# A change to a kernel

A Trainium2 kernel in raw Bass. Each change is traced through the code before it is run; then its result is given, and at the end why.

## The inputs

From the reference program:

~~~python
D_MODEL = 1024
BATCH = 1
SEQ = 512
DEPTH = 1
DA_HEADS = 8
DA_DH = 64
DA_QK = DA_HEADS * 2 * DA_DH
DA_V = DA_HEADS * 2 * DA_DH
DA_QBLOCK = 128
ROPE_THETA = 10000.0
GDN_HEADS = 8
GDN_DK = 128
GDN_DV = 128
GDN_QK = GDN_HEADS * GDN_DK
GDN_VW = GDN_HEADS * GDN_DV
GDN_CONV_DIM = 2 * GDN_QK + GDN_VW
CONV_K = 5
GDN_CHUNK = 64
N_EXPERTS = 16
EXPERT_FF = 2048
CAP_FACTOR = 2
NORM_EPS = 1e-6
IN_WIDTH = 2 * DA_QK + DA_V + GDN_CONV_DIM + GDN_VW + 4 * GDN_HEADS + 2 * D_MODEL
CHUNK = 64
Q_BLOCK = 128
A_HEADS = 4
A_HEAD_DIM = 128
A_WIDTH = A_HEADS * A_HEAD_DIM
A_KV_RANK = 128
IDX_HEADS = 8
IDX_DIM = 64
TOPK_MAX = 256
B_HEADS = 4
B_KEY_DIM = 128
B_VAL_DIM = 128
B_WIDTH = B_HEADS * B_VAL_DIM
B_FORGET = B_HEADS * B_KEY_DIM
D_MIX = A_WIDTH + B_WIDTH
REL_BUCKETS = 32
REL_MAX_DIST = 256
DEEPNORM_ALPHA = (2.0 * DEPTH) ** 0.25
DEEPNORM_BETA = (8.0 * DEPTH) ** -0.25
LN_EPS = 1e-5
RMS_EPS = 1e-6
D_IN_PROJ = int(sum(n for _, n in _SPLITS))
def setup_inputs(seed=0):
    out = dict(first_inputs(seed))
    for name, value in second_inputs(seed + 1).items():
        if name != "x":
            out[name + "_2"] = value
    return out
def setup_inputs(seed=0):
    import zlib
    import numpy as np
    out = dict(_drawn_inputs(seed))
    spreads = {}
    factors = {'gdn_norm_w': 5.323,
     'lambda_q1': 5.717,
     'lambda_k1': 8.0,
     'subln_w': 4.576,
     'norm2_w': 4.173,
     'norm_f_w': 2.734,
     'w_uk_2': 3.175,
     'kv_norm_g_2': 8.0,
     'rel_bias_2': 8.0,
     'lb_logits_2': 4.594,
     'hgrn_norm_g_2': 5.81,
     'ln_b_2': 2.87}
    for name, (base, spread) in spreads.items():
        noise = np.random.default_rng([zlib.crc32(name.encode()), seed]).standard_normal(out[name].shape)
        drawn = base * np.exp(spread * noise) if base else spread * noise
        out[name] = __import__('jax').numpy.asarray(drawn.astype(out[name].dtype))
    for name, factor in factors.items():
        out[name] = (out[name] * factor).astype(out[name].dtype)
    return out
~~~

## The kernel

This version passes the check below. Parts that the changes do not touch are left out, as marked.

~~~python
import math
from contextlib import ExitStack
import numpy as np
import concourse.bass as bass
from concourse import mybir
F32 = mybir.dt.float32
ALU = mybir.AluOpType
ACT = mybir.ActivationFunctionType
AX = mybir.AxisListType.X
P = 128
S = 512
NT = S // P
D = 1024
KD = D // P
HEADS = 8
# ... lines 16 to 20 left out
CAP = 2 * S // NE
# ... lines 22 to 25 left out
LEVELS = [1, 2, 4, 8, 16, 32, 64]
NL = len(LEVELS)
TOPK = 128
BIG = 3.0e38
# ... lines 30 to 37 stand in the diff
T_COS = T_ROT + P
T_SIN = T_COS + S
T_BUCKET = T_SIN + S
T_ALL = T_BUCKET + REL
def shape_table():
    i, j = np.arange(P)[:, None], np.arange(P)[None, :]
    t = np.zeros((P, T_ALL), np.float32)
    t[:, T_ID:T_ID + P] = i == j
    t[:, T_ONE:T_ONE + P] = 1.0
    t[:, T_LE:T_LE + P] = i <= j
# ... lines 48 to 55 stand in the diff
        for m in range(32):
            rot[b + m + 32, b + m] = -1.0
            rot[b + m, b + m + 32] = 1.0
    t[:, T_ROT:T_ROT + P] = rot
    inv = np.float32(10000.0) ** (-np.arange(0, 64, 2, dtype=np.float32) / np.float32(64))
    ang = np.arange(S, dtype=np.float32)[None, :] * inv[np.arange(P) % 32][:, None]
    t[:, T_COS:T_COS + S] = np.cos(ang)
    t[:, T_SIN:T_SIN + S] = np.sin(ang)
    rel = np.arange(REL) - 511
    n = np.abs(rel)
    nf = np.maximum(n, 1).astype(np.float32)
    large = 8 + (np.log(nf / np.float32(8)) / np.float32(math.log(256 / 8)) * np.float32(8)).astype(np.int32)
    bucket = np.where(rel > 0, 16, 0) + np.where(n < 8, n, np.minimum(large, 15))
# ... lines 69 to 83 left out
def build(nc, io):
    ctx = ExitStack()
    counts = {}
    with ctx:
# ... lines 88 to 100 left out
            cleared.extend(spent)
            spent.clear()
# ... lines 103 to 109 stand in the diff
        HT = sb("HT", KD * S)
        SL = [sb(f"SL{i}", SLAB) for i in range(4)]
        R12 = sb("R12", 2 * SLAB)
        R = [None, R12[:, 0:SLAB], R12[:, SLAB:2 * SLAB]] + [sb(f"R{i}", SLAB) for i in range(3, 7)]
        wab_ = sb("wab", KD * 32)
        small = sb("small", 1100)
        x3 = X[:, :].rearrange("p (t d) -> p t d", t=NT)
        hT = HT[:, :].rearrange("p (k s) -> p k s", k=KD)
        at = [0]
        def take(n):
            at[0] += n
            assert at[0] <= 1100
            return small[:, at[0] - n:at[0]]
# ... lines 123 to 129 left out
        gg = take(64)
        beta = take(64)
        eG = take(64)
        G = take(64)
        nbeG = take(64)
        decs = take(64)
        gl = take(64)
# ... lines 137 to 145 left out
        def A():
# ... lines 147 to 170 left out
        rows = R[6]
# ... lines 172 to 174 left out
        with nc.Block() as block:
            @block.sync
            def _(sp):
                for t in range(NT):
                    sp.dma_start(x3[:, t, :], io["x"][0, t * P:(t + 1) * P, :]).then_inc(tile_in[t], 16)
                sp.dma_start(tab[:, :], io["table"][:, 0:T_KEEP]).then_inc(tab_in, 16)
# ... lines 181 to 185 left out
            def _(act):
                a = A()
                conv_rows = io["conv_w"][0].rearrange("t (c p) -> (t c) p", p=P)
                act.dma_start(rows[0:120, 0:P], conv_rows).then_inc(rows_in, 16)
                at_row = 0
                for name, n in (("norm1_w", 8), ("norm2_w", 8), ("subln_w", 1), ("gdn_norm_w", 1),
# ... lines 192 to 194 left out
                    act.dma_start(rows[at_row:at_row + n, P:2 * P], src).then_inc(rows_in, 16)
                    at_row += n
                for i, name in enumerate(("lambda_q1", "lambda_k1", "lambda_q2", "lambda_k2")):
                    act.dma_start(lamrow[:, i, :], io[name].to_broadcast([P, 64])).then_inc(bc_in, 16)
                for i, name in enumerate(("a_log_fwd", "a_log_bwd", "dt_bias_fwd", "dt_bias_bwd")):
                    act.dma_start(al[:, 8 * i:8 * i + 8], io[name].to_broadcast([P, 8])).then_inc(bc_in, 16)
# ... lines 201 to 232 left out
            def _(pe):
# ... lines 234 to 236 left out
                pe.transpose(PS[7][:, 0:30], rows[0:30, P:2 * P], ident[0:30, 0:30]).then_inc(vec_t, 1)
# ... lines 238 to 488 left out
        gk = R[2][:, :].rearrange("p (h s) -> p h s", h=HEADS)
# ... lines 490 to 499 left out
        FAR = [u for u in SEQ if u >= NEAR]
        AT = {u: n for n, u in enumerate(FAR)}
# ... lines 502 to 508 left out
        with nc.Block() as block:
            @block.tensor
            def _(pe):
# ... lines 512 to 542 left out
                for p in range(NC3 + 2):
                    if 1 <= p <= NC3 and SEQ[p - 1] in NTH:
                        sums(SEQ[p - 1])
                    if p == 2:
# ... lines 547 to 550 left out
                        pe.matmul(PS[7][:, 0:64], ones, gg, start=True, stop=True).then_inc(pre["cum_done"], 1)
# ... lines 552 to 598 left out
            def _(dve):
                v = V()
                tt, stt = nc.vector.tensor_tensor, nc.vector.scalar_tensor_tensor
                def convolve(p):
                    u = SEQ[p]
                    x_ = raw_of(u)
                    if u in AT:
                        dve.wait_ge(p3_done, AT[u] + 1)
                    if p >= 3:
                        if SEQ[p - 3] in NTH:
                            dve.wait_ge(qk_norm, NTH[SEQ[p - 3]] + 1)
                        else:
                            dve.wait_ge(tr3, AT[SEQ[p - 3]] + 1)
# ... lines 612 to 622 left out
                for p in range(NC3 + 1):
# ... lines 624 to 631 left out
                    if p == 0:
                        for d in range(2):
                            v(nc.vector.tensor_scalar(cut[d], (tri_le, tri_ge)[d], BIG, -BIG, ALU.mult, ALU.add))
                        dve.wait_ge(pre["sp_ready"], 1)
                        v(stt(sa, sa, 0.0, sb_, ALU.max, ALU.add))
                        v(nc.vector.tensor_scalar(beta, beta, 1.0, None, ALU.add))
                        v(nc.vector.reciprocal(beta, beta))
                        v(stt(v16(gg), v16(sa), -1.0, al[:, 0:16].unsqueeze(1).to_broadcast([P, NT, 16]),
                              ALU.mult, ALU.mult), pre["g_ready"])
                    if p == 2:
                        dve.wait_ge(pre["cum_done"], 1)
                        v(nc.vector.tensor_copy(G, PS[6][:, 0:64]))
                        v(tt(decs, PS[7][:, 0:64], G, ALU.subtract), pre["G_ready"])
                    if p == 4:
                        dve.wait_ge(pre["sp_ready"], 2)
                        v(stt(nbeG, eG, -1.0, beta, ALU.mult, ALU.mult), pre["pre_ready"])
# ... lines 648 to 650 left out
        names = ("AT", "A", "X", "PM", "RR", "BV", "XT0", "XT1", "QK0", "QK1", "QD0", "QD1")
        bufs = [dict(zip(names, places[d * len(names):])) for d in range(2)]
# ... lines 653 to 659 stand in the diff
        E4 = {n: sem("d_" + n) for n in names}
# ... lines 661 to 666 stand in the diff
        def chunk(s, d):
            return s if d == 0 else NT - 1 - s
        def each(n):
            s, hg = PAIRS[n]
            for d in range(2):
                B = bufs[d]
                yield 2 * n + d, d, chunk(s, d), [hg * 4 + i for i in range(4)], B, {k: B[k + str(n % 2)] for k in ("XT", "QK", "QD")}
        def flat(ap):
            return ap.rearrange("p h n -> p (h n)")
        def bank(d, i):
            return PS[4 * d + i]
        def part(ps, i):
            return ps[:, i * P:(i + 1) * P]
        zs = R[5][:, :].rearrange("p (h s) -> p h s", h=HEADS)
        mT = R[6][:, :].rearrange("p (k s) -> p k s", k=KD)
        piece = [X[:, i * 1024:(i + 1) * 1024].rearrange("p (k n) -> p k n", k=KD) for i in range(2)]
# ... lines 683 to 686 left out
        piece_in = [sem(f"piece_in{i}") for i in range(2)]
        def extra(n, i):
# ... lines 689 to 695 stand in the diff
                for m, (kind, j) in enumerate(EXTRA):
                    if m >= 2:
# ... lines 698 to 704 left out
                sp.wait_ge(E4["BT_ready"], 2 * (NL - 2) * (len(PAIRS) - 1) + 2)
                load_slab(sp, 4, w_in[:, GATE_G:GATE_G + 512], 512)
# ... lines 707 to 724 stand in the diff
                    m = extra(n, i)
# ... lines 726 to 738 stand in the diff
                    m_.then_inc(E4["ex_done"], 1)
                def emptied(n, i):
                    m = extra(n, i)
                    if m is not None:
                        pe.wait_ge(E4["ex_out"], m + 1)
                        if EXTRA[m][0] != "attn":
                            pe.wait_ge(E4["ex_dve"], m + 1 - KD)
                def turn_A(n):
                    for q, d, c, heads, B, W in each(n):
                        pe.wait_ge(E4["A_ready"], q + 1)
                        for i in range(4):
# ... lines 750 to 794 stand in the diff
                def scan_v(n):
                    for q, d, c, heads, B, W in each(n):
                        pe.wait_ge(E4["rr_ready"], q + 1)
                        pe.wait_ge(E4["XL_ready"], q + 1)
                        for i in range(4):
                            m = pe.matmul(part(bank(d, 3), i), W["XT"][:, i, :], B["RR"][:, i, :], start=True, stop=True)
                        m.then_inc(E4["vn_done"], 1)
                def scan_o(n):
                    for q, d, c, heads, B, W in each(n):
                        pe.wait_ge(E4["vn_ready"], q + 1)
                        for i, h in enumerate(heads):
                            pe.matmul(part(bank(d, 3), i), B["RR"][:, i, :], W["QK"][:, i, :], start=True, stop=False)
                            m = pe.matmul(part(bank(d, 3), i), St[:, d * 8 + h, :], W["QD"][:, i, :], start=False, stop=True)
                        m.then_inc(E4["o_done"], 1)
                def scan_s(n):
                    for q, d, c, heads, B, W in each(n):
                        pe.wait_ge(E4["o_ready"], q + 1)
                        pe.wait_ge(E4["vs_ready"], q + 1)
# ... lines 813 to 822 stand in the diff
                    if inv:
                        turn_A(n)
                    if scan:
                        scan_v(n - 1)
                    more(n, 1)
# ... lines 828 to 839 stand in the diff
                nc.scalar.preload_act_table_set("exp_and_others")
                def copy_out(wait, n, dst, src, done):
                    act.wait_ge(wait, n)
                    a(nc.scalar.activation(flat(dst), src[:, :], ACT.Copy), done)
                def more(n, i):
                    m = extra(n, i)
                    if m is None:
                        return
                    kind, j = EXTRA[m]
                    act.wait_ge(E4["ex_done"], m + 1)
                    if kind == "attn":
                        a(nc.scalar.activation(mT[:, j, :], extra_bank(i)[:, :], ACT.Copy, scale=0.5), E4["ex_out"])
                    else:
                        if kind == "z":
                            act.wait_ge(E4["ex_dve"], j + 1)
# ... lines 855 to 878 stand in the diff
                    more(n, 1)
                    more(n, 2)
                    if n < len(PAIRS):
                        for l in range(1, NL):
                            evac_P(n, l)
            @block.gpsimd
# ... lines 885 to 907 stand in the diff
                    if n < len(PAIRS):
# ... lines 909 to 915 stand in the diff
                tt = nc.vector.tensor_tensor
                f4 = lambda ap: ap.rearrange("p (h n) -> p h n", h=4)
                def more(n, i):
                    m = extra(n, i)
                    if m is None or EXTRA[m][0] == "attn":
                        return
                    kind, j = EXTRA[m]
                    dve.wait_ge(E4["ex_out"], m + 1)
                    if kind == "gate":
# ... lines 925 to 980 stand in the diff
        spent.extend([proj_done, raw_ready, rot_done, rope_done, slab_used, va_evac, score_done, max_ready,
                      exp_done, pd_ready, pT_done, pT_ready, pv_done, oT_evac, rstd2, sq_ready, ss_done, norm_done,
# ... lines 983 to 1013 left out
        PER = 12
        DOWN = (0, 2, 1, 3)
# ... lines 1016 to 1021 left out
        def load2(eng, i):
            name, c0 = PROJ2[i]
            if name == "misc":
                dst = SL[i % 2][:, 0:KD * MISC].rearrange("p (k n) -> p k n", k=KD)
                for to, c, n in ((0, A_CKV, P), (P, A_IK, 64), (P + 64, A_IK, 64), (2 * P, A_IW, 8)):
                    eng.dma_start(dst[:, :, to:to + n], w2[:, c:c + n].rearrange("(k p) n -> p k n", p=P)).then_inc(slab_in[i % 2], 16)
# ... lines 1028 to 1032 left out
        def expert_slab(eng, r):
            x, part = r // PER, r % PER
            if part < 8:
                w, rows, f0 = (w_gate, w_up)[part // 4], 256, part % 4 * 256
            else:
                w, rows, f0 = w_down, 512, DOWN[part - 8] * 512
            src = w[x, f0:f0 + rows, :].rearrange("(p k) n -> p (k n)", p=P)
            eng.dma_start(RING[r % NR][:, :], src).then_inc(ring_in[r % NR], 16)
        with nc.Block() as block:
            @block.sync
            def _(sp):
# ... lines 1044 to 1049 left out
                for r in range(NE * PER):
                    if r == 0:
                        sp.wait_ge(p5, KD)
                    elif r == 2:
                        sp.wait_ge(p5, 2 * KD)
                        sp.dma_start(n2row, io["norm2_w"].to_broadcast([P, D])).then_inc(E6["n2"], 16)
# ... lines 1056 to 1067 left out
            def _(pe):
# ... lines 1069 to 1186 left out
                for q in range(NPAIR):
# ... lines 1188 to 1213 left out
                    for n in range(2 * NT):
# ... lines 1215 to 1217 left out
                        pe.matmul(OB[half][:, :], STc[:, t, :], YP[:, half * 512:(half + 1) * 512], start=True, stop=True)\
                          .then_inc(E7["o_done"], 1)
            @block.scalar
            def _(act):
# ... lines 1222 to 1249 left out
                def gathered(q, hf):
                    act.wait_ge(E7["xg"], 2 * q + hf + 1)
                    nc.scalar.activation(XC[q % 2][:, 4 * hf:4 * hf + 4, :], OB[hf][:, :].rearrange("p (k n) -> p k n", k=4),
                                         ACT.Copy).then_inc(E7["xc"], 1)
# ... lines 1254 to 1266 left out
            def _(dve):
# ... lines 1268 to 1312 left out
                for q in range(NPAIR):
                    for e in range(2):
# ... lines 1315 to 1322 left out
                        rows = slice(e * CAP, (e + 1) * CAP)
                        nc.vector.tensor_copy(YP[rows, 0:512], DB[0:CAP, :])
                        nc.vector.tensor_copy(YP[rows, 512:1024], DB[CAP:P, :]).then_inc(E7["y"], 1)
# ... lines 1326 to 1328 left out
                    for n in range(2 * NT):
                        t, half = n // 2, n % 2
                        xs = x3[:, t, half * 512:(half + 1) * 512]
                        dve.wait_ge(E7["o_done"], 8 * q + n + 1)
                        tt(xs, xs, OB[half][:, :], ALU.add).then_inc(E7["o_free"], 1)
        spent.extend([p5, gate5, merge5, m5, out5, *E4.values(), *E6.values(), *E7.values()])
        clear_spent()
# ... lines 1336 to 1342 stand in the diff
        with nc.Block() as block:
            @block.sync
            def _(sp):
                sp.dma_start(nfrow, io["norm_f_w"].unsqueeze(0).to_broadcast([P, D])).then_inc(E8["nf"], 16)
                sp.dma_start(kvrow, io["kv_norm_g_2"].to_broadcast([P, P])).then_inc(E8["misc"], 16)
                sp.dma_start(w_uk, io["w_uk_2"][0].rearrange("h d r -> d h r")).then_inc(E8["misc"], 16)
# ... lines 1349 to 1351 left out
            def _(act):
                a = A()
# ... lines 1354 to 1357 left out
                for k in range(KD):
                    act.wait_ge(E8["t_done"], k + 1)
                    a(nc.scalar.activation(hT[:, k, :], PS[k % 4][:, :], ACT.Copy), E8["t_evac"])
# ... lines 1361 to 1424 left out
        with nc.Block() as block:
# ... lines 1426 to 1446 left out
            def _(pool):
# ... lines 1448 to 1458 left out
                pool.wait_ge(E12["Q"], NL)
# ... lines 1460 to 1463 left out
            def _(pe):
# ... lines 1465 to 1499 left out
                def turn_keys():
                    pe.wait_ge(E12["kd"], 1)
                    pe.wait_ge(E12["sc"], S_AT[NL - 1] + 2)
# ... lines 1503 to 1508 left out
                def scan(c):
                    if c == 0:
                        pe.wait_ge(E12["te"], 4)
                        pe.wait_ge(E12["qe"], 1)
                        pe.wait_ge(E12["sc"], S_AT[NL] + 2)
# ... lines 1514 to 1540 left out
                def q_lat(h):
# ... lines 1542 to 1547 left out
                    pe.matmul(PS[5 - h % 2][:, :], w_uk[:, h, :], aqT[:, h, :], start=True, stop=True).then_inc(E9["ql"], 1)
# ... lines 1549 to 1590 left out
            def _(act):
# ... lines 1592 to 1602 left out
                for n, (i, name, j) in enumerate(UNITS):
# ... lines 1604 to 1644 left out
                    if n == LEVEL0 + NL:
                        act.wait_ge(E12["s"], S_AT[NL - 1] + 2)
                        a(cp(FB[0], bb, ACT.Exp), E12["e"])
                        a(cp(eL, c16(bb)[:, :, P - 1], ACT.Exp), E12["el"])
                        act.wait_ge(E12["diff"], NL + 1)
# ... lines 1650 to 1675 left out
            def _(dve):
# ... lines 1677 to 1702 left out
                def add(i):
# ... lines 1704 to 1737 left out
                def scan(c):
# ... lines 1739 to 1743 left out
                    for h in range(4):
                        ps = PS[4 + c % 2][:, h * P:(h + 1) * P]
                        sem_ = E12["S"] if h == 3 else None
                        if c == 0:
                            v(nc.vector.tensor_copy(Sb[:, h, :], ps), sem_)
                        else:
                            v(stt(Sb[:, h, :], Sb[:, h, :], eL[:, 4 * h + c:4 * h + c + 1], ps, ALU.mult, ALU.add), sem_)
# ... lines 1751 to 1889 left out
        E13 = {n: sem("l_" + n) for n in ("rows", "y", "x", "sum", "nm", "var", "out", "st")}
        with nc.Block() as block:
            @block.sync
            def _(sp):
                sp.dma_start(lgrow, io["ln_g_2"].to_broadcast([P, D])).then_inc(E13["rows"], 16)
                sp.dma_start(lbrow, io["ln_b_2"].to_broadcast([P, D])).then_inc(E13["rows"], 16)
# ... lines 1896 to 1920 left out
            def _(dve):
                v = V()
                dve.wait_ge(E13["rows"], 32)
# ... lines 1924 to 1952 left out
~~~

## The check

Each version is built for the chip and then run in the instruction-level simulator with its race detector on. The run must end, and the outputs must be finite and agree with the reference within bounds. A version can fail by a data race, a semaphore race, a deadlock, NaN or inf, wrong values, a read of memory that it has not written, or a refusal by the build. The simulator fills memory that was never written with NaN and refuses most reads of bytes that still belong to an earlier tile.

## Change 1, to the kernel above

~~~diff
--- before.py
+++ after.py
@@ -30,8 +30,8 @@
 STRUCK = 3.2e38
 ALPHA = 2.0 ** 0.25
 REL = 640
-T_ID, T_ONE, T_LE, T_GE, T_LOW = 0, 128, 256, 384, 512
-T_UP = T_LOW + NL * P
+T_ID, T_ONE, T_LE, T_GE, T_PACK = 0, 128, 256, 384, 512
+T_UP = T_PACK + 13 * 64
 T_IOTA = T_UP + NL * P
 T_KEEP = T_IOTA + CAP
 T_ROT = T_KEEP
@@ -48,8 +48,11 @@
     t[:, T_GE:T_GE + P] = i >= j
     for n, s in enumerate(LEVELS):
         low = (i // (2 * s) == j // (2 * s)) & (i % (2 * s) >= s) & (j % (2 * s) < s)
-        t[:, T_LOW + n * P:T_LOW + (n + 1) * P] = low
         t[:, T_UP + n * P:T_UP + (n + 1) * P] = low.T
+        if s < 64:
+            for h, m in enumerate((low, low.T)):
+                t[:, T_PACK + (6 * h + n) * 64:T_PACK + (6 * h + n + 1) * 64] = np.tile(m[0:64, 0:64], (2, 1))
+    t[:, T_PACK + 768:T_PACK + 832] = np.tile(np.eye(64), (2, 1))
     t[:, T_IOTA:T_IOTA + CAP] = np.arange(1, CAP + 1)
     rot = np.zeros((P, P), np.float32)
     for b in (0, 64):
@@ -103,7 +106,8 @@
         tab = sb("tab", T_KEEP)
         ident, ones = tab[:, T_ID:T_ID + P], tab[:, T_ONE:T_ONE + P]
         tri_le, tri_ge = tab[:, T_LE:T_LE + P], tab[:, T_GE:T_GE + P]
-        low = [tab[:, T_LOW + n * P:T_LOW + (n + 1) * P] for n in range(NL)]
+        low64, up64 = ([tab[:, T_PACK + (6 * h + n) * 64:T_PACK + (6 * h + n + 1) * 64] for n in range(NL - 1)] for h in range(2))
+        ident64 = tab[:, T_PACK + 768:T_PACK + 832]
         up = [tab[:, T_UP + n * P:T_UP + (n + 1) * P] for n in range(NL)]
         iota = tab[:, T_IOTA:T_IOTA + CAP]
         X = sb("X", NT * D)
@@ -653,7 +657,7 @@
         St = X[:, 2048:4096].rearrange("p (a d) -> p a d", a=2 * HEADS)
         OG = SL[3][:, :]
         ogT = OG.rearrange("p (h s) -> p h s", h=HEADS)
-        names = ("st_zero", "gram_done", "diff_ready", "dec_ready",
+        names = ("st_zero", "gram_done", "row_done", "row_read", "diff_ready", "ae_ready", "qe_ready", "dec_ready",
                  "decm_ready", "A_ready", "at_done", "AT_ready", "X_ready", "T_done", "XT_ready", "XL_ready", "BT_ready", "P_done", "P_ready",
                  "XX_done", "ks_done", "bv_ready", "rr_ready", "vn_done", "vn_ready", "vs_ready", "o_done", "s_done",
                  "o_ready", "S_ready", "sq4", "ss4", "rstd4", "og_ready", "ex_done", "ex_out", "ex_dve")
@@ -661,6 +665,10 @@
         PAIRS = [(s, hg) for s in range(NT) for hg in range(2)]
         def all4(ap):
             return ap.unsqueeze(1).to_broadcast([P, 4, P])
+        def four(ap):
+            return ap.unsqueeze(1).to_broadcast([P, 4, 64])
+        def packed(ap, at=0):
+            return flat(ap)[:, at:at + 256].rearrange("p (h n) -> p h n", h=4)
         def cols4(ap, c, d, hg):
             n = c * 16 + d * 8 + hg * 4
             return bc(ap[:, n:n + 4], P)
@@ -689,7 +697,10 @@
             m = EX0[n] + i
             return m if m < EX0[n + 1] else None
         def extra_bank(i):
-            return (bank(0, 0), bank(1, 0), bank(0, 2))[i]
+            return (bank(0, 0), bank(0, 1), bank(1, 1))[i]
+        BLK = (slice(0, 64), slice(64, 128))
+        def goes_on(n):
+            return PAIRS[n][0] < NT - 1
         with nc.Block() as block:
             @block.sync
             def _(sp):
@@ -707,18 +718,28 @@
             @block.tensor
             def _(pe):
                 pe.wait_ge(E4["st_zero"], 1)
-                def gram(n):
+                def rows(n):
                     for q, d, c, heads, B, W in each(n):
-                        cs = slice(c * P, (c + 1) * P)
-                        for i, h in enumerate(heads):
-                            col = c * 16 + d * 8 + h
-                            pe.matmul(part(bank(d, 0), i), gg[:, col:col + 1].to_broadcast([P, P]),
-                                      (tri_le, tri_ge)[d], start=True, stop=True)
                         if n:
                             pe.wait_ge(E4["XL_ready"], q - 1)
                         for i, h in enumerate(heads):
-                            pe.matmul(part(bank(d, 1), i), gk[:, h, cs], gk[:, h, cs], start=True, stop=True)
+                            col = c * 16 + d * 8 + h
+                            m = pe.transpose(part(bank(d, 0), i), G[:, col:col + 1].to_broadcast([P, P]), ident)
+                        m.then_inc(E4["row_done"], 1)
+                def gram_k(n, d_):
+                    for q, d, c, heads, B, W in each(n):
+                        if d == d_:
+                            if n:
+                                emptied(n - 1, 1 + d)
+                            for i, h in enumerate(heads):
+                                kc = gk[:, h, c * P:(c + 1) * P]
+                                pe.matmul(part(bank(d, 1), i), kc, kc, start=True, stop=True)
+                def gram_q(n):
+                    for q, d, c, heads, B, W in each(n):
+                        if n:
+                            pe.wait_ge(E4["XT_ready"], (n * (NL - 1) - 1) * 2 + d + 1)
                         for i, h in enumerate(heads):
+                            cs = slice(c * P, (c + 1) * P)
                             m = pe.matmul(part(bank(d, 2), i), gk[:, h, cs], gq[:, h, cs], start=True, stop=True)
                         m.then_inc(E4["gram_done"], 1)
                 def more(n, i):
@@ -726,13 +747,15 @@
                     if m is None:
                         return
                     pe.wait_ge(piece_in[m % 2], 16 * (m // 2 + 1))
-                    if n < len(PAIRS):
-                        if i < 2:
-                            pe.wait_ge(E4["dec_ready"], 2 * n + i + 1)
+                    if n == len(PAIRS):
+                        if i == 0:
+                            pe.wait_ge(E4["XL_ready"], 2 * n - 1)
                         else:
-                            pe.wait_ge(E4["X_ready"], n * 2 * (NL - 1) + 1)
-                    elif i == 2:
-                        pe.wait_ge(E4["XT_ready"], 2 * (NL - 1) * n - 1)
+                            emptied(n - 1, i)
+                    elif i == 0:
+                        pe.wait_ge(E4["dec_ready"], 2 * n + 1)
+                    else:
+                        pe.wait_ge(E4["AT_ready"], 2 * n + i)
                     src = oaT if EXTRA[m][0] == "attn" else hT
                     for k in range(KD):
                         m_ = pe.matmul(extra_bank(i)[:, :], piece[m % 2][:, k, :], src[:, k, :], start=(k == 0), stop=(k == KD - 1))
@@ -750,45 +773,63 @@
                             m = pe.transpose(part(bank(d, 1), i), B["A"][:, i, :], ident)
                         m.then_inc(E4["at_done"], 1)
                 def side(d, outer):
-                    return slice(64, 128) if (d == 0) == outer else slice(0, 64)
-                def turn_X(n, l, q, d, B):
-                    pe.wait_ge(E4["X_ready"], (n * (NL - 1) + l) * 2 + d + 1)
-                    if l == 0 and d == 0:
-                        emptied(n, 2)
-                    for i in range(4):
-                        m = pe.transpose(part(bank(d, 2), i), B["X"][:, i, :], ident)
-                    m.then_inc(E4["T_done"], 1)
-                def level_P(n, l):
+                    return BLK[(d == 0) == outer]
+                def level_P(n, l, d_):
                     for q, d, c, heads, B, W in each(n):
-                        turn_X(n, l - 1, q, d, B)
-                        if l == 1:
-                            emptied(n, d)
-                        if l < NL - 1:
+                        if d == d_:
+                            pe.wait_ge(E4["X_ready"], (n * (NL - 1) + l - 1) * 2 + d + 1)
+                            if l == 1 and d == 0:
+                                emptied(n, 0)
                             pe.wait_ge(E4["BT_ready"], (n * (NL - 2) + l - 1) * 2 + d + 1)
                             for i in range(4):
-                                m = pe.matmul(part(bank(d, 0), i), B["A"][:, i, :], B["X"][:, i, :], start=True, stop=True)
-                        else:
+                                for r in BLK:
+                                    m = pe.matmul(bank(d, 0)[r, 64 * i:64 * i + 64], packed(B["A"])[r, i, :], packed(B["X"])[r, i, :],
+                                                  start=True, stop=True)
+                            m.then_inc(E4["P_done"], 1)
+                def level_X(n, l, d_):
+                    for q, d, c, heads, B, W in each(n):
+                        if d == d_:
+                            pe.wait_ge(E4["P_ready"], (n * (NL - 1) + l - 1) * 2 + d + 1)
+                            pe.wait_ge(E4["XT_ready"], (n * (NL - 1) + l - 1) * 2 + d + 1)
+                            for i in range(4):
+                                for r in BLK:
+                                    m = pe.matmul(bank(d, 0)[r, 256 + 64 * i:256 + 64 * i + 64], packed(B["X"], 256)[r, i, :],
+                                                  packed(B["PM"])[r, i, :], start=True, stop=True)
+                            m.then_inc(E4["XX_done"], 1)
+                def level_XT(n, l, d_):
+                    for q, d, c, heads, B, W in each(n):
+                        if d == d_:
+                            for i in range(4):
+                                for r in BLK:
+                                    m = pe.matmul(bank(d, 2)[r, 64 * i:64 * i + 64], packed(B["PM"])[r, i, :], packed(B["X"], 256)[r, i, :],
+                                                  start=True, stop=True)
+                            m.then_inc(E4["T_done"], 1)
+                def widest_P(n):
+                    pe.wait_ge(E4["X_ready"], (n + 1) * (NL - 1) * 2)
+                    for i in range(4):
+                        for q, d, c, heads, B, W in each(n):
                             r, w = side(d, False), side(d, True)
-                            for i in range(4):
-                                m = pe.matmul(bank(d, 0)[w, 64 * i:64 * i + 64], B["AT"][r, i, w], B["X"][r, i, r], start=True, stop=True)
-                        m.then_inc(E4["P_done"], 1)
-                def level_X(n, l):
-                    for q, d, c, heads, B, W in each(n):
-                        pe.wait_ge(E4["P_ready"], (n * (NL - 1) + l - 1) * 2 + d + 1)
-                        pe.wait_ge(E4["XT_ready"], (n * (NL - 1) + l - 1) * 2 + d + 1)
-                        if l < NL - 1:
-                            for i in range(4):
-                                m = pe.matmul(part(bank(d, 1), i), W["XT"][:, i, :], B["PM"][:, i, :], start=True, stop=True)
-                        else:
+                            m = pe.matmul(bank(d, 0)[w, 64 * i:64 * i + 64], packed(B["AT"], 256)[r, i, :], packed(B["X"])[r, i, :],
+                                          start=True, stop=True)
+                            if i == 3:
+                                m.then_inc(E4["P_done"], 1)
+                def widest_X(n):
+                    pe.wait_ge(E4["P_ready"], (n + 1) * (NL - 1) * 2)
+                    pe.wait_ge(E4["XT_ready"], (n + 1) * (NL - 1) * 2)
+                    for i in range(4):
+                        for q, d, c, heads, B, W in each(n):
                             r, w = side(d, False), side(d, True)
-                            for i in range(4):
-                                m = pe.matmul(bank(d, 1)[r, 64 * i:64 * i + 64], flat(B["PM"])[w, 64 * i:64 * i + 64], W["XT"][w, i, w],
-                                              start=True, stop=True)
-                        m.then_inc(E4["XX_done"], 1)
+                            m = pe.matmul(bank(d, 0)[r, 256 + 64 * i:256 + 64 * i + 64], packed(B["PM"])[w, i, :], W["XT"][w, i, w],
+                                          start=True, stop=True)
+                            if i == 3:
+                                m.then_inc(E4["XX_done"], 1)
                 def scan_ks(n):
                     for q, d, c, heads, B, W in each(n):
                         if n >= 1:
-                            pe.wait_ge(E4["S_ready"], q - 1)
+                            if goes_on(n - 1):
+                                pe.wait_ge(E4["S_ready"], q - 1)
+                            else:
+                                pe.wait_ge(E4["o_ready"], q - 1)
                         for i, h in enumerate(heads):
                             m = pe.matmul(part(bank(d, 3), i), gk[:, h, c * P:(c + 1) * P], St[:, d * 8 + h, :], start=True, stop=True)
                         m.then_inc(E4["ks_done"], 1)
@@ -813,10 +854,13 @@
                         for i, h in enumerate(heads):
                             m = pe.matmul(part(bank(d, 3), i), gkt[:, c, h, :], B["BV"][:, i, :], start=True, stop=True)
                         m.then_inc(E4["s_done"], 1)
+                for d in range(2):
+                    gram_k(0, d)
+                gram_q(0)
                 for n in range(len(PAIRS) + 1):
                     inv, scan = n < len(PAIRS), n >= 1
                     if inv:
-                        gram(n)
+                        rows(n)
                     if scan:
                         scan_ks(n - 1)
                     more(n, 0)
@@ -828,12 +872,25 @@
                     if scan:
                         scan_o(n - 1)
                     more(n, 2)
-                    if scan:
+                    if scan and goes_on(n - 1):
                         scan_s(n - 1)
                     if inv:
-                        for l in range(1, NL):
-                            level_P(n, l)
-                            level_X(n, l)
+                        for l in range(1, NL - 1):
+                            level_P(n, l, 0)
+                            if l > 1:
+                                level_XT(n, l - 1, 1)
+                            level_P(n, l, 1)
+                            level_X(n, l, 0)
+                            level_XT(n, l, 0)
+                            level_X(n, l, 1)
+                        level_XT(n, NL - 2, 1)
+                        if n + 1 < len(PAIRS):
+                            gram_k(n + 1, 0)
+                        widest_P(n)
+                        if n + 1 < len(PAIRS):
+                            gram_k(n + 1, 1)
+                            gram_q(n + 1)
+                        widest_X(n)
             @block.scalar
             def _(act):
                 a = A()
@@ -855,24 +912,25 @@
                         a(nc.scalar.activation(zs[:, j, :], extra_bank(i)[:, :], ACT.Tanh, scale=0.5), E4["ex_out"])
                 def evac_P(n, l):
                     for q, d, c, heads, B, W in each(n):
-                        copy_out(E4["T_done"], (n * (NL - 1) + l - 1) * 2 + d + 1, W["XT"], bank(d, 2), E4["XT_ready"])
-                        if l < NL - 1:
-                            copy_out(E4["P_done"], (n * (NL - 1) + l - 1) * 2 + d + 1, B["PM"], bank(d, 0), E4["P_ready"])
-                        else:
-                            w = slice(64, 128) if d == 0 else slice(0, 64)
-                            act.wait_ge(E4["P_done"], (n * (NL - 1) + l - 1) * 2 + d + 1)
-                            a(nc.scalar.activation(flat(B["PM"])[w, 0:256], bank(d, 0)[w, 0:256], ACT.Copy), E4["P_ready"])
+                        act.wait_ge(E4["P_done"], (n * (NL - 1) + l - 1) * 2 + d + 1)
+                        w = slice(0, P) if l < NL - 1 else BLK[1 - d]
+                        a(nc.scalar.activation(flat(B["PM"])[w, 0:256], bank(d, 0)[w, 0:256], ACT.Copy), E4["P_ready"])
                 for n in range(len(PAIRS) + 1):
                     if n < len(PAIRS):
                         for q, d, c, heads, B, W in each(n):
+                            act.wait_ge(E4["row_read"], q + 1)
+                            a(nc.scalar.activation(flat(W["QD"]), bank(d, 0)[:, :], ACT.Exp), E4["dec_ready"])
+                        for q, d, c, heads, B, W in each(n):
                             act.wait_ge(E4["diff_ready"], q + 1)
-                            a(nc.scalar.activation(B["A"], B["A"], ACT.Exp))
-                            a(nc.scalar.activation(W["QK"], W["QK"], ACT.Exp))
-                            a(nc.scalar.activation(flat(W["QD"]), bank(d, 0)[:, :], ACT.Exp), E4["dec_ready"])
+                            a(nc.scalar.activation(B["A"], B["A"], ACT.Exp), E4["ae_ready"])
+                            a(nc.scalar.activation(W["QK"], W["QK"], ACT.Exp), E4["qe_ready"])
                     more(n, 0)
                     if n < len(PAIRS):
                         for q, d, c, heads, B, W in each(n):
-                            copy_out(E4["at_done"], q + 1, B["AT"], bank(d, 1), E4["AT_ready"])
+                            act.wait_ge(E4["at_done"], q + 1)
+                            for to, r, w in ((0, BLK[0], BLK[0]), (0, BLK[1], BLK[1]), (256, BLK[d], BLK[1 - d])):
+                                a(nc.scalar.activation(packed(B["AT"], to)[r], bank(d, 1)[r, :].rearrange("p (h n) -> p h n", h=4)[:, :, w], ACT.Copy),
+                                  E4["AT_ready"] if to else None)
                     if n:
                         for q, d, c, heads, B, W in each(n - 1):
                             copy_out(E4["vn_done"], q + 1, B["RR"], bank(d, 3), E4["vn_ready"])
@@ -885,23 +943,28 @@
             def _(pool):
                 g = G_()
                 tt = nc.gpsimd.tensor_tensor
-                g(nc.gpsimd.memset(St, 0.0), E4["st_zero"])
+                g(nc.gpsimd.memset(St, 0.0))
+                for d in range(2):
+                    for b in range(2):
+                        g(nc.gpsimd.memset(bufs[d]["XT" + str(b)][BLK[1 - d], :, BLK[d]], 0.0), E4["st_zero"] if d and b else None)
                 for n in range(len(PAIRS) + 1):
                     if n:
                         for q, d, c, heads, B, W in each(n - 1):
                             if n >= 2:
-                                pool.wait_ge(E4["s_done"], q - 1)
+                                pool.wait_ge(E4["s_done" if goes_on(n - 2) else "rr_ready"], q - 1)
                             g(tt(B["BV"], gv[:, c, heads[0]:heads[0] + 4, :], cols4(beta, c, d, heads[0] // 4), ALU.mult), E4["bv_ready"])
                     if n < len(PAIRS):
                         for q, d, c, heads, B, W in each(n):
+                            pool.wait_ge(E4["ae_ready"], q + 1)
+                            g(tt(B["A"], B["A"], cols4(beta, c, d, heads[0] // 4), ALU.mult), E4["decm_ready"])
+                        for q, d, c, heads, B, W in each(n):
                             pool.wait_ge(E4["dec_ready"], q + 1)
-                            g(tt(B["A"], B["A"], cols4(beta, c, d, heads[0] // 4), ALU.mult), E4["decm_ready"])
                             g(tt(W["QD"], W["QD"], gq[:, heads[0]:heads[0] + 4, c * P:(c + 1) * P], ALU.mult))
                         for q, d, c, heads, B, W in each(n):
                             pool.wait_ge(E4["AT_ready"], q + 1)
                             pool.wait_ge(E4["X_ready"], n * 2 * (NL - 1) + d + 1)
-                            g(tt(B["A"], B["AT"], all4((up, low)[d][1]), ALU.mult), E4["BT_ready"])
-                    if n:
+                            g(tt(packed(B["A"]), packed(B["AT"]), four((up64, low64)[d][1]), ALU.mult), E4["BT_ready"])
+                    if n and goes_on(n - 1):
                         for q, d, c, heads, B, W in each(n - 1):
                             pool.wait_ge(E4["vn_ready"], q + 1)
                             g(tt(B["BV"], B["RR"], cols4(decs, c, d, heads[0] // 4), ALU.mult), E4["vs_ready"])
@@ -909,7 +972,7 @@
                         for l in range(2, NL - 1):
                             for q, d, c, heads, B, W in each(n):
                                 pool.wait_ge(E4["P_done"], (n * (NL - 1) + l - 2) * 2 + d + 1)
-                                g(tt(B["A"], B["AT"], all4((up, low)[d][l]), ALU.mult), E4["BT_ready"])
+                                g(tt(packed(B["A"]), packed(B["AT"]), four((up64, low64)[d][l]), ALU.mult), E4["BT_ready"])
             @block.vector
             def _(dve):
                 v = V()
@@ -925,56 +988,81 @@
                         v(nc.vector.scalar_tensor_tensor(mT[:, j, :], zs[:, j, :], 1.0, mT[:, j, :], ALU.add, ALU.mult), E4["ex_dve"])
                     else:
                         v(nc.vector.scalar_tensor_tensor(zs[:, j, :], zs[:, j, :], 1.0, extra_bank(i)[:, :], ALU.add, ALU.mult), E4["ex_dve"])
+                def outputs(n):
+                    for q, d, c, heads, B, W in each(n):
+                        o = ogT[:, heads[0]:heads[0] + 4, c * P:(c + 1) * P]
+                        dve.wait_ge(E4["o_done"], q + 1)
+                        if PAIRS[n][0] < NT // 2:
+                            v(nc.vector.tensor_copy(o, f4(bank(d, 3)[:, :])), E4["o_ready"])
+                        else:
+                            v(tt(o, o, f4(bank(d, 3)[:, :]), ALU.add), E4["o_ready"])
+                def states(n):
+                    for q, d, c, heads, B, W in each(n):
+                        dve.wait_ge(E4["s_done"], q + 1)
+                        for i, h in enumerate(heads):
+                            col = c * 16 + d * 8 + h
+                            v(nc.vector.scalar_tensor_tensor(St[:, d * 8 + h, :], St[:, d * 8 + h, :], gl[:, col:col + 1],
+                                                             part(bank(d, 3), i), ALU.mult, ALU.add),
+                              E4["S_ready"] if i == 3 else None)
                 def level(n, l):
                     for q, d, c, heads, B, W in each(n):
                         dve.wait_ge(E4["XX_done"], (n * (NL - 1) + l - 1) * 2 + d + 1)
                         if l < NL - 1:
-                            v(tt(B["X"], B["X"], f4(bank(d, 1)[:, :]), ALU.subtract), E4["X_ready"])
+                            v(tt(packed(B["X"]), packed(B["X"]), f4(bank(d, 0)[:, 256:512]), ALU.subtract), E4["X_ready"])
+                            dve.wait_ge(E4["T_done"], (n * (NL - 2) + l - 1) * 2 + d + 1)
+                            xt, dt = packed(B["X"], 256), f4(bank(d, 2)[:, 0:256])
+                            if l < NL - 2:
+                                v(tt(xt, xt, dt, ALU.subtract), E4["XT_ready"])
+                            else:
+                                for b, r in enumerate(BLK):
+                                    v(tt(W["XT"][r, :, r], xt[r], dt[r], ALU.subtract), E4["XT_ready"] if b else None)
                         else:
-                            r, w = (slice(0, 64), slice(64, 128)) if d == 0 else (slice(64, 128), slice(0, 64))
-                            dve.wait_ge(E4["XT_ready"], (n * (NL - 1) + l - 1) * 2 + d + 1)
-                            v(nc.vector.tensor_scalar(W["XT"][r, :, w], bank(d, 1)[r, 0:256].rearrange("p (h n) -> p h n", h=4), -1.0, None,
-                                                      ALU.mult), E4["XL_ready"])
+                            r, w = BLK[d], BLK[1 - d]
+                            v(nc.vector.tensor_scalar(W["XT"][r, :, w], f4(bank(d, 0)[r, 256:512]), -1.0, None, ALU.mult), E4["XL_ready"])
+                def right(n, d_):
+                    for q, d, c, heads, B, W in each(n):
+                        if d == d_:
+                            dve.wait_ge(E4["ks_done"], q + 1)
+                            v(tt(B["RR"], f4(bank(d, 3)[:, :]), cols4(nbeG, c, d, heads[0] // 4), ALU.mult))
+                            dve.wait_ge(E4["bv_ready"], q + 1)
+                            v(tt(B["RR"], B["RR"], B["BV"], ALU.add), E4["rr_ready"])
                 for n in range(len(PAIRS) + 1):
                     inv, scan = n < len(PAIRS), n >= 1
                     if inv:
                         for q, d, c, heads, B, W in each(n):
-                            dve.wait_ge(E4["gram_done"], q + 1)
-                            v(tt(B["A"], f4(bank(d, 0)[:, :]), cols4(G, c, d, heads[0] // 4), ALU.subtract))
+                            dve.wait_ge(E4["row_done"], q + 1)
+                            v(tt(B["A"], f4(bank(d, 0)[:, :]), cols4(G, c, d, heads[0] // 4), ALU.subtract), E4["row_read"])
+                        for q, d, c, heads, B, W in each(n):
                             v(tt(W["QK"], B["A"], all4(cut[d]), ALU.min))
                             v(nc.vector.scalar_tensor_tensor(B["A"], B["A"], -1.0, all4(cut[1 - d]), ALU.mult, ALU.min), E4["diff_ready"])
                     if scan:
-                        for q, d, c, heads, B, W in each(n - 1):
-                            dve.wait_ge(E4["ks_done"], q + 1)
-                            v(tt(B["RR"], f4(bank(d, 3)[:, :]), cols4(nbeG, c, d, heads[0] // 4), ALU.mult))
-                            dve.wait_ge(E4["bv_ready"], q + 1)
-                            v(tt(B["RR"], B["RR"], B["BV"], ALU.add), E4["rr_ready"])
+                        right(n - 1, 0)
                     if inv:
                         for q, d, c, heads, B, W in each(n):
                             dve.wait_ge(E4["decm_ready"], q + 1)
+                            dve.wait_ge(E4["gram_done"], q + 1)
                             v(tt(B["A"], f4(bank(d, 1)[:, :]), B["A"], ALU.mult), E4["A_ready"])
+                    if scan:
+                        right(n - 1, 1)
+                    if inv:
+                        for q, d, c, heads, B, W in each(n):
+                            for r in BLK:
+                                v(tt(packed(B["X"])[r], B["A"][r, :, r], four((low64, up64)[d][0])[r], ALU.mult))
+                            v(tt(packed(B["X"]), four(ident64), packed(B["X"]), ALU.subtract), E4["X_ready"])
+                        for q, d, c, heads, B, W in each(n):
+                            dve.wait_ge(E4["qe_ready"], q + 1)
                             v(tt(W["QK"], f4(bank(d, 2)[:, :]), W["QK"], ALU.mult))
-                            v(tt(B["X"], B["A"], all4((low, up)[d][0]), ALU.mult))
-                            v(tt(B["X"], all4(ident), B["X"], ALU.subtract), E4["X_ready"])
+                        for q, d, c, heads, B, W in each(n):
+                            dve.wait_ge(E4["AT_ready"], q + 1)
+                            v(tt(packed(B["X"], 256), packed(B["AT"]), four((up64, low64)[d][0]), ALU.mult))
+                            v(tt(packed(B["X"], 256), four(ident64), packed(B["X"], 256), ALU.subtract), E4["XT_ready"])
                     more(n, 0)
+                    more(n, 1)
                     if scan:
-                        for q, d, c, heads, B, W in each(n - 1):
-                            o = ogT[:, heads[0]:heads[0] + 4, c * P:(c + 1) * P]
-                            dve.wait_ge(E4["o_done"], q + 1)
-                            if PAIRS[n - 1][0] < NT // 2:
-                                v(nc.vector.tensor_copy(o, f4(bank(d, 3)[:, :])), E4["o_ready"])
-                            else:
-                                v(tt(o, o, f4(bank(d, 3)[:, :]), ALU.add), E4["o_ready"])
-                    more(n, 1)
+                        outputs(n - 1)
                     more(n, 2)
-                    if scan:
-                        for q, d, c, heads, B, W in each(n - 1):
-                            dve.wait_ge(E4["s_done"], q + 1)
-                            for i, h in enumerate(heads):
-                                col = c * 16 + d * 8 + h
-                                v(nc.vector.scalar_tensor_tensor(St[:, d * 8 + h, :], St[:, d * 8 + h, :], gl[:, col:col + 1],
-                                                                 part(bank(d, 3), i), ALU.mult, ALU.add),
-                                  E4["S_ready"] if i == 3 else None)
+                    if scan and goes_on(n - 1):
+                        states(n - 1)
                     if inv:
                         for l in range(1, NL):
                             level(n, l)
@@ -1336,7 +1424,7 @@
         nfrow = R[1][:, 0:D]
         junk = R[5][:, :].rearrange("p (t d) -> p t d", t=NT)
         E8 = {n: sem("f_" + n) for n in ("nf", "rstd", "x", "t_done", "t_evac", "misc")}
-        w_uk = tab[:, T_LOW:T_LOW + 512].rearrange("p (h r) -> p h r", h=4)
+        w_uk = tab[:, T_PACK:T_PACK + 512].rearrange("p (h r) -> p h r", h=4)
         onehot = R[1][0:32, 2560:2560 + REL]
         rb = R[1][0:32, 3200:3204]
         kvrow = stat128
~~~

### Trace

1. Hunks in order.
- Table: `T_LOW` (896 columns) becomes `T_PACK` (832), holding 6 low masks, 6 up masks and an identity, each 64 wide.
- Semaphores `row_done`, `row_read`, `ae_ready`, `qe_ready`; helpers `four`, `packed`.
- Extras move to banks (0,0), (0,1), (1,1).
- PE: `rows`, `gram_k`, `gram_q`; waits in `more`; packed levels; `level_XT` replaces the transposes of X; `widest_P/X`; `goes_on` skips; gram prefetch.
- ACT: Exp split into QD, A and QK; AT evacuated in three pieces; XT evacuation gone.
- Pool: memsets of XT corners, BV wait, packed BT.
- DVE: packed X and XT, `right` split by d, new order.
- `w_uk` moves to `T_PACK`.

2. Table. Last mask: h=1, n=5 at `T_PACK + 11*64`, ending at 768; identity 768 to 832; `T_UP` is 1344. For s up to 32 the mask has period 2s dividing 64, so tiling block (0,0) serves both halves. `w_uk` takes 512 of 832 columns. The table shrinks by 64 columns. Whether unprinted lines still name `low` is not shown.

3. `rows`. The transpose of a broadcast G column gives G_j along the free axis in every partition, the same as the removed `gg` product with the triangle. G comes from an earlier block. Bank (d,0) was last read by DVE at the widest level of n-1; `wait_ge(XL_ready, q - 1)` with q=2n+d is exactly that count. For n=3, d=1: 6, XL's sixth increment.

4. Can ACT and DVE collide on bank (d,0)? ACT waits `row_read` q+1, incremented by the DVE subtraction. `more(n,0)` waits `dec_ready` 2n+1, after the ACT read. No collision.

5. Counts, NL=7. `X_ready` and `XT_ready`: initial plus levels 1 to 5, so 6 per n and d. `level_X` waits (6n+l-1)*2+d+1; l=1, n=0, d=0 gives 1; l=5, n=7, d=1 gives 94, and the widest waits 96. `T_done`: levels 1 to 5, DVE waits (5n+l-1)*2+d+1. PE issues XT(1,0), then XT(1,1) after P(2,0), then XT(2,0), and so on, so d alternates; `level_XT(n, NL-2, 1)` closes the set. `P_done` and `XX_done`: 6 per n and d, and the widest increments at i==3 for d=0 then d=1. `BT_ready`: 1+4=5, matching NL-2.

6. Algebra. P = (masked AT).T @ X = A_l X. X part: (XT).T @ PM = X A X. XT part: PM.T @ XT = (X A X).T. Masks: d=0 uses low for X, up for AT and XT. Widest, d=0: r=0:64, w=64:128. AT's off-diagonal piece is rows BLK[0], columns BLK[1], stored at 256. P lands on partitions w; then PM.T @ XT_ww lands on r and is written negated to XT[r,:,w]. d=1 mirrors this.

7. Who writes the rest of XT? Diagonal blocks at level 5 by DVE, XT[r,:,w] at level 6. The corner [BLK[1-d], :, BLK[d]] is memset on Pool for both buffers and both d; the last memset increments `st_zero`, PE's first wait. Nothing else printed writes it, so it stays zero.

8. Buffer reuse in the levels. PM(d1) is read by XT(l,1), and overwritten only after `P_done` of (l+1,1), issued later on PE; the Trainium skill states matmuls complete in program order (TensorE page). P(l+1,d) overwrites bank (d,0) only after `X_ready` of (l,d), so DVE's read is over. X(l,d) waits `P_ready`. XT(l+1,d) follows X(l+1,d), which waited `XT_ready` of (l,d), freeing bank (d,2) and the packed XT. Pool rewrites A only after `P_done` of the previous level.

9. Could the two row tiles in `level_P` collide? They use rows 0:64 and 64:128 and write the same bank at partitions 0:64 and 64:128. The Trainium skill (PSUM page) measures the collision per bank and 32-partition quadrant; these quadrants are disjoint. Its quoted guide is stricter by bank for row tiles, so a little risk remains. Each product is a single start/stop matmul, so cleared bits lose nothing.

10. Gram prefetch. `gram_k(n+1,d)` overwrites bank (d,1): extras 1 and 2 are closed by `emptied(n, 1+d)`; with no extra, AT's evacuation is covered because `level_X` waited `XT_ready`, made after `AT_ready`. `gram_q(n+1)` waits ((n+1)*6-1)*2+d+1; for n=0, d=0 that is 11, level 5's increment, after which bank (0,2) is free. QK's read of bank 2 precedes the first XT increment in DVE order. QK, QD and XT alternate on n%2, and their n-2 readers are in PE iteration n-1, before `rows(n)`.

11. Extras. n<8: `more(n,1)` and `more(n,2)` wait `AT_ready` 2n+1 and 2n+2, one increment per q since only the third copy carries it. n=8: i=0 waits `XL_ready` 15; the others wait for extras of iteration 7.

12. Skips. `goes_on` is false for n=6,7. `scan_ks(7)` then waits `o_ready` 13 or 14, the last reader of bank (d,3) for 6. Pool's BV(7) waits `rr_ready` q-1; with no vs product, DVE's addition was BV(6)'s last reader. Earlier counts stay contiguous because the skipped ones are last.

13. Cycle hunt, middle iteration. DVE: subtract, diff, right(d0), A, right(d1), X, QK, XT. PE: `rows`, ks, more0, `turn_A`, `scan_v`. `turn_A` needs A, which needs Pool beta, ACT Exp and diff, none of which needs `right`. `scan_v` needs right(d1), placed before DVE waits on `AT_ready`. ACT's AT copy follows `more(n,0)`, whose matmuls precede `turn_A`. DVE's more(n,1) waits on ACT after vn, needing only `scan_v`. more(n,2) comes after `outputs(n-1)`, matching PE's order. No cycle.

14. DVE dependency through an op carrying a semaphore: A is subtracted with `row_read`, then read by a later `v`. The body of V is not printed, but the old code also fed A, written with `A_ready`, to a later `v` without a printed wait. Partition starts are 0 or 64 and match across the operands of DVE's changed operations.

15. The riskiest new access is the early write of banks (d,1) and (d,2) for n+1; `emptied(n, 1 + d)` and the `XT_ready` wait close it. Mixed row tiles in one bank and the unprinted semaphore total are the residue. The forecast is a pass.

Verdict before the run: it passes the check (chance of passing: 83 in 100).

### Result

The version passed the check. It also gave the right result on a Trainium2 chip.

## Why change 1 passed

A near version failed with a data race:

~~~text
PsumBankConflict: PSUM bank conflict (core 0): Activation READ(PS0) and the earlier DVE READ(PS0) both use PSUM bank 0, partitions 0-31, and nothing orders them: the earlier instruction is DVE instruction #448 and engine Activation is only synchronized with DVE instructions through #447.
Prior Instruction I-7840 : DVE TensorTensor wait:S[d_row_done]>=1 out=[dt.float32@SL0_set+512:[[4096, 128], [1, 512]]] in=[dt.float32@PS0_set:[[512, 128], [1, 512]], dt.float32@small_set+410:[[1100, 128], [1, 4], [0, 128]]] op=AluOpType.subtract  update:S[d_row_read]++1
[cut]
~~~

From that version to this one:

~~~diff
--- before.py
+++ after.py
@@ -755,5 +755,4 @@
                     elif i == 0:
                         pe.wait_ge(E4["dec_ready"], 2 * n + 1)
-                        pe.wait_ge(E4["row_read"], 2 * n + 1)
                     else:
                         pe.wait_ge(E4["AT_ready"], 2 * n + i)
@@ -920,5 +919,5 @@
                     if n < len(PAIRS):
                         for q, d, c, heads, B, W in each(n):
-                            act.wait_ge(E4["row_done"], q + 1)
+                            act.wait_ge(E4["row_read"], q + 1)
                             a(nc.scalar.activation(flat(W["QD"]), bank(d, 0)[:, :], ACT.Exp), E4["dec_ready"])
                         for q, d, c, heads, B, W in each(n):
@@ -1034,4 +1033,5 @@
                             dve.wait_ge(E4["row_done"], q + 1)
                             v(tt(B["A"], f4(bank(d, 0)[:, :]), cols4(G, c, d, heads[0] // 4), ALU.subtract), E4["row_read"])
+                        for q, d, c, heads, B, W in each(n):
                             v(tt(W["QK"], B["A"], all4(cut[d]), ALU.min))
                             v(nc.vector.scalar_tensor_tensor(B["A"], B["A"], -1.0, all4(cut[1 - d]), ALU.mult, ALU.min), E4["diff_ready"])
~~~

The place that could break most easily is PSUM bank (d,0), which holds the transposed G row. Two engines read it: DVE with `tt(B["A"], f4(bank(d, 0)[:, :]), ...)` and ACT with `activation(flat(W["QD"]), bank(d, 0)[:, :], ACT.Exp)`. The line that keeps them apart is `act.wait_ge(E4["row_read"], q + 1)`, because `row_read` is incremented by the DVE subtraction itself.

In the near version ACT waited on `row_done`, the same PE signal that releases DVE, so both readers could start together. The message names an Activation read of PS0 and DVE instruction #448, with `wait:S[d_row_done]>=1` and `update:S[d_row_read]++1`. ACT was ordered only through #447. Neither access writes, yet the message counts this as a conflict. The Trainium skill's PSUM page agrees: ScalarE and VectorE reads of one bank and quadrant collide, and colliding reads mostly return wrong data.

PE's own `row_read` wait could then go. `dec_ready` 2n+1 comes from ACT's Exp, which already follows `row_read`, so the extra that overwrites bank (0,0) comes after both readers.

The early gram writes hold as well. `emptied(n - 1, 1 + d)` guards bank (d,1), and the `XT_ready` wait guards bank (d,2).

The trace in hindsight. The forecast was right, and step 4 decided it: it follows ACT's wait on `row_read` to the DVE subtraction and then `dec_ready` to PE, the order that the near version lacked. Step 15 ranks the gram prefetch as riskier, though step 4's line is the one whose absence a run punished.

The pass and the chip result settle step 9's doubt about two row tiles in one bank for this kernel's diagonal 64-row tiles, and the semaphore total in step 15. Steps 2, 7, 11 and 14 lean in part on left-out lines: other users of `low`, what shares the XT buffers, the extras schedule, and the body of `V`.

To carry over. When a change gives one PSUM bank and quadrant a reader on ACT and another on DVE, check that the second waits on a semaphore the first reader increments, or on one raised by an engine that has itself waited for that reader, not only on the producer's signal that releases both. Reads against reads count as a conflict.
